# Keeping the low halves of the mixer weights in DRAM after the first chunk and reloading them into the ring for later chunks

A Trainium2 kernel in raw Bass, reviewed for correctness before it was run.

## The reference

~~~python
import jax, jax.numpy as jnp
from jax import lax
import numpy as np
D_MODEL = 1024
BATCH = 1
SEQ = 2048
DEPTH = 1
D_MIX = D_MODEL
D_POOL = D_MIX // 2
POOL_WINDOWS = (2, 4, 8, 16)
N_POOL_GROUPS = len(POOL_WINDOWS)
POOL_GROUP = D_POOL // N_POOL_GROUPS
D_CONV = D_MIX - D_POOL
CONV_WIDTH = 3
D_PROJ = D_POOL + 3 * D_CONV
N_EXPERTS = 16
N_EXPERT_GROUPS = 4
EXPERTS_PER_GROUP = N_EXPERTS // N_EXPERT_GROUPS
TOP_K = 2
D_EXPERT = D_MODEL // 2
EXPERT_BLOCK = 128
ALPHA = float((2 * DEPTH) ** 0.25)
BETA = float((8 * DEPTH) ** -0.25)
LN_EPS = 1e-5
kernel_name = "hybrid_pool_conv_grouped_moe_deepnorm"
def layer_norm(x, g, b):
    xf = x.astype(jnp.float32)
    mu = jnp.mean(xf, axis=-1, keepdims=True)
    xc = xf - mu
    var = jnp.mean(xc * xc, axis=-1, keepdims=True)
    return (xc * lax.rsqrt(var + LN_EPS) * g + b).astype(x.dtype)
def causal_multiscale_pool(v, pool_w, pool_scale):
    bsz, s, _ = v.shape
    vf = v.astype(jnp.float32)
    csum = jnp.cumsum(vf, axis=1)
    n_avail = jnp.arange(1, s + 1, dtype=jnp.float32)
    outs = []
    for g, win in enumerate(POOL_WINDOWS):
        sl = slice(g * POOL_GROUP, (g + 1) * POOL_GROUP)
        cg = csum[..., sl]
        prev = jnp.pad(cg, ((0, 0), (win, 0), (0, 0)))[:, :s]
        mean = (cg - prev) / jnp.minimum(n_avail, float(win))[None, :, None]
        outs.append(mean - vf[..., sl])
    pooled = jnp.stack(outs, axis=2).astype(v.dtype)
    mixed = jnp.einsum("bsgc,gcd->bsgd", pooled, pool_w).reshape(bsz, s, D_POOL)
    return mixed * pool_scale
def gated_short_conv(gate_b, gate_c, u, conv_w, conv_b):
    z = gate_c * u
    y = lax.conv_general_dilated(
        z, conv_w[:, None, :], window_strides=(1,), padding=[(CONV_WIDTH - 1, 0)],
        dimension_numbers=("NWC", "WIO", "NWC"), feature_group_count=D_CONV)
    return gate_b * (y + conv_b)
def hybrid_mixer(h, w_in, pool_w, pool_scale, conv_w, conv_b, w_out):
    proj = h @ w_in
    v = proj[..., :D_POOL]
    gb = proj[..., D_POOL:D_POOL + D_CONV]
    gc = proj[..., D_POOL + D_CONV:D_POOL + 2 * D_CONV]
    u = proj[..., D_POOL + 2 * D_CONV:]
    pool_out = causal_multiscale_pool(v, pool_w, pool_scale)
    conv_out = gated_short_conv(gb, gc, u, conv_w, conv_b)
    return jnp.concatenate([pool_out, conv_out], axis=-1) @ w_out
def grouped_moe(x, w_router, router_bias, w1, w3, w2):
    t, d = x.shape
    probs = jax.nn.softmax((x @ w_router).astype(jnp.float32), axis=-1)
    sel = probs + router_bias.astype(jnp.float32)
    grp_score = lax.top_k(sel.reshape(t, N_EXPERT_GROUPS, EXPERTS_PER_GROUP), 2)[0].sum(-1)
    gidx = jnp.argmax(grp_score, axis=-1)
    gmask = jnp.arange(N_EXPERT_GROUPS)[None, :] == gidx[:, None]
    emask = jnp.repeat(gmask, EXPERTS_PER_GROUP, axis=1)
    _, eidx = lax.top_k(jnp.where(emask, sel, -jnp.inf), TOP_K)
    gate = jnp.take_along_axis(probs, eidx, axis=-1)
    gate = gate / jnp.sum(gate, axis=-1, keepdims=True)
    m = t * TOP_K
    flat_e = eidx.reshape(m).astype(jnp.int32)
    flat_tok = jnp.arange(m, dtype=jnp.int32) // TOP_K
    order = jnp.argsort(flat_e, stable=True)
    e_sorted = flat_e[order]
    counts = jnp.bincount(flat_e, length=N_EXPERTS)
    starts = jnp.cumsum(counts) - counts
    padded = ((counts + EXPERT_BLOCK - 1) // EXPERT_BLOCK) * EXPERT_BLOCK
    pend = jnp.cumsum(padded)
    pstarts = pend - padded
    rank = jnp.arange(m, dtype=jnp.int32) - starts[e_sorted]
    dest_sorted = (pstarts[e_sorted] + rank).astype(jnp.int32)
    dest = jnp.zeros((m,), jnp.int32).at[order].set(dest_sorted)
    n_rows = ((m + EXPERT_BLOCK - 1) // EXPERT_BLOCK + N_EXPERTS) * EXPERT_BLOCK
    n_blocks = n_rows // EXPERT_BLOCK
    xbuf = jnp.zeros((n_rows, d), x.dtype).at[dest].set(x[flat_tok])
    blk_start = jnp.arange(n_blocks, dtype=jnp.int32) * EXPERT_BLOCK
    blk_e = jnp.minimum(jnp.searchsorted(pend, blk_start, side="right"), N_EXPERTS - 1)
    def expert_block(args):
        xb, e = args
        hid = jax.nn.silu(xb @ w1[e]) * (xb @ w3[e])
        return hid @ w2[e]
    ybuf = lax.map(expert_block, (xbuf.reshape(n_blocks, EXPERT_BLOCK, d), blk_e))
    ybuf = ybuf.reshape(n_rows, d)
    y = ybuf[dest].reshape(t, TOP_K, d) * gate[..., None].astype(x.dtype)
    return jnp.sum(y, axis=1)
def setup_inputs(seed: int = 0) -> dict:
    key = jax.random.key(seed)
    ks = jax.random.split(key, 20)
    f32 = jnp.float32
    nrm = lambda k, shape: jax.random.normal(k, shape, f32)
    return {
        "x": nrm(ks[0], (BATCH, SEQ, D_MODEL)),
        "ln_in_g": 1.0 + 0.02 * nrm(ks[1], (D_MODEL,)),
        "ln_in_b": 0.02 * nrm(ks[2], (D_MODEL,)),
        "w_in": nrm(ks[3], (DEPTH, D_MODEL, D_PROJ)) * D_MODEL ** -0.5,
        "pool_w": nrm(ks[4], (DEPTH, N_POOL_GROUPS, POOL_GROUP, POOL_GROUP)) * POOL_GROUP ** -0.5,
        "pool_scale": 1.0 + 0.1 * nrm(ks[5], (DEPTH, D_POOL)),
        "conv_w": nrm(ks[6], (DEPTH, CONV_WIDTH, D_CONV)) * CONV_WIDTH ** -0.5,
        "conv_b": 0.02 * nrm(ks[7], (DEPTH, D_CONV)),
        "w_out": nrm(ks[8], (DEPTH, D_MIX, D_MODEL)) * (D_MIX ** -0.5 * BETA),
        "ln1_g": 1.0 + 0.02 * nrm(ks[9], (DEPTH, D_MODEL)),
        "ln1_b": 0.02 * nrm(ks[10], (DEPTH, D_MODEL)),
        "w_router": nrm(ks[11], (D_MODEL, N_EXPERTS)) * D_MODEL ** -0.5,
        "router_bias": 0.01 * nrm(ks[12], (N_EXPERTS,)),
        "exp_w1": nrm(ks[13], (DEPTH, N_EXPERTS, D_MODEL, D_EXPERT)) * D_MODEL ** -0.5,
        "exp_w3": nrm(ks[14], (DEPTH, N_EXPERTS, D_MODEL, D_EXPERT)) * D_MODEL ** -0.5,
        "exp_w2": nrm(ks[15], (DEPTH, N_EXPERTS, D_EXPERT, D_MODEL)) * (D_EXPERT ** -0.5 * BETA),
        "ln2_g": 1.0 + 0.02 * nrm(ks[16], (DEPTH, D_MODEL)),
        "ln2_b": 0.02 * nrm(ks[17], (DEPTH, D_MODEL)),
    }
def reference(x, ln_in_g, ln_in_b, w_in, pool_w, pool_scale, conv_w, conv_b, w_out,
              ln1_g, ln1_b, w_router, router_bias, exp_w1, exp_w3, exp_w2, ln2_g, ln2_b):
    bsz, s, d = x.shape
    h = layer_norm(x, ln_in_g, ln_in_b)
    for l in range(DEPTH):
        mix = hybrid_mixer(h, w_in[l], pool_w[l], pool_scale[l], conv_w[l], conv_b[l], w_out[l])
        h = layer_norm(ALPHA * h + mix, ln1_g[l], ln1_b[l])
        ffn = grouped_moe(h.reshape(bsz * s, d), w_router, router_bias,
                          exp_w1[l], exp_w3[l], exp_w2[l]).reshape(bsz, s, d)
        h = layer_norm(ALPHA * h + ffn, ln2_g[l], ln2_b[l])
    return h
_drawn_inputs = setup_inputs
def setup_inputs(seed=0):
    import zlib
    import numpy as np
    out = dict(_drawn_inputs(seed))
    spreads = {}
    factors = {}
    for name, (base, spread) in spreads.items():
        noise = np.random.default_rng([zlib.crc32(name.encode()), seed]).standard_normal(out[name].shape)
        drawn = base * np.exp(spread * noise) if base else spread * noise
        out[name] = __import__('jax').numpy.asarray(drawn.astype(out[name].dtype))
    for name, factor in factors.items():
        out[name] = (out[name] * factor).astype(out[name].dtype)
    return out
~~~

## The kernel before

This version passed the check below.

Parts that the change does not touch are left out, as marked.

~~~python
from contextlib import ExitStack
import numpy as np
import concourse.bass as bass
import concourse.mybir as mybir
F32 = mybir.dt.float32
F32R = mybir.dt.float32r
F16 = mybir.dt.float16
I32 = mybir.dt.int32
U32 = mybir.dt.uint32
ACT = mybir.ActivationFunctionType
ALU = mybir.AluOpType
AX = mybir.AxisListType
P = 128
SEQ = 2048
D = 1024
KT = D // P
CHUNK = 512
NCH = SEQ // CHUNK
TPC = CHUNK // P
NT = SEQ // P
WINDOWS = (2, 4, 8, 16)
NG = len(WINDOWS)
HIST = 16
CONV_W = 3
NE = 16
NEG = 4
EPG = NE // NEG
DE = 512
FT = DE // P
ALPHA = float(2.0 ** 0.25)
EPS = 1e-5
UNIT = 2048
RING = 8
RING1 = 4
CU = 12
EU = 6
MU = NCH * CU
NB = 48
NBP = NB + 1
CAP = SEQ // P
COLS = NE * CAP
NONE = float(SEQ)
ROW = D + NE
ALIGN = 128
PHASE = 512
class Chain:
    def __init__(self, eng, sem):
        self.eng, self.sem, self.n = eng, sem, 0
    def mark(self, ins):
        ins.then_inc(self.sem, 1)
        self.n += 1
        return self.n
    def need(self, value):
        self.eng.wait_ge(self.sem, value)
    def link(self, ins):
        self.need(self.mark(ins))
def carry(eng, sem):
    eng.sem_inc(sem, 1)
def build(nc, x, ln_in_g, ln_in_b, w_in, pool_w, pool_scale, conv_w, conv_b, w_out, ln1_g, ln1_b,
          w_router, router_bias, exp_w1, exp_w3, exp_w2, ln2_g, ln2_b, out):
    h0_dram = nc.dram_tensor("h0_scratch", (SEQ, D), F32).ap()
    h1_dram = nc.dram_tensor("h1_scratch", (SEQ, ROW), F32).ap()
    sum_dram = nc.dram_tensor("sum_scratch", (SEQ, D), F32).ap()
    x_rows, out_rows = x[0], out[0]
    w_in_v = w_in[0].rearrange("(k p) (s g c) -> p k s g c", p=P, s=4, g=NG)
    w_out_v = w_out[0].rearrange("(a b r p) (n c) -> p b n a r c", p=P, a=2, b=2, n=2)
    w1_v = exp_w1[0].rearrange("(g i) (k p) f -> i g p k f", p=P, g=NEG)
    w3_v = exp_w3[0].rearrange("(g i) (k p) f -> i g p k f", p=P, g=NEG)
    w2_v = exp_w2[0].rearrange("(g i) (k p) n -> i g p k n", p=P, g=NEG)
    with ExitStack() as ctx:
        def sb(name, shape, dt=F32):
            return ctx.enter_context(nc.sbuf_tensor(name, shape, dt))
        def sem(name):
            return ctx.enter_context(nc.semaphore(name))
        def aligned(name, to):
            gap = (to - (nc.sbuf_base + 31) // 32 * 32) % PHASE
            if gap:
                sb(name, [P, gap // 4])
        ring_hi = sb("ring_hi", [P, RING, UNIT], F32R)
        ring_hi_end = nc.sbuf_base
        ring_at = ring_hi_end - 4 * RING * UNIT
        ring_lo = sb("ring_lo", [P, RING, UNIT], F32R)
        ring_lo_end = nc.sbuf_base
        stage = sb("stage", [P, 2, UNIT])
        ident = sb("ident", [P, P])
        iota_c = sb("iota_c", [P, COLS], F16)
        upper = sb("upper", [P, P], F16)
        ones = sb("ones", [P, P], F16)
        lists = sb("lists", [P, 2, COLS], F16)
        seen = sb("seen", [P, NE], F16)
        ids = sb("ids", [P, NT])
        bias_bc = sb("bias_bc", [P, NE])
        tri = sb("tri", [P, EPG, EPG])
        small = sb("small", [P, 64])
        small_at = nc.sbuf_base - 4 * 64
        stats = small[:, 0:12].rearrange("p (a b) -> p a b", a=2)
        mv, vareps, rstd, half = small[:, 12:14], small[:, 14:15], small[:, 15:16], small[:, 16:17]
        mv_1, vareps_1, rstd_1 = small[:, 28:30], small[:, 30:31], small[:, 31:32]
        gate_0, lack = small[:, 17:18], small[:, 18:19]
        more, step_2 = small[:, 19:20], small[:, 20:21]
        out_last = nc.alloc_sbuf_tensor_at("out_last", [P, 1], U32, offset=small_at + 4 * 40)
        gat_2 = nc.alloc_sbuf_tensor_at("gat_2", [P, 1], U32, offset=small_at + 4 * 32)
        gat_0 = nc.alloc_sbuf_tensor_at("gat_0", [P, 1], U32, offset=small_at + 4 * 24)
        ARENA = 15488
        aligned("arena_pad", ring_at)
        arena = sb("arena", [P, ARENA])
        arena_at = nc.sbuf_base - 4 * ARENA
        LOW = ARENA - (EU - 2) * UNIT
# ... lines 109 to 125 left out
        wr = m("wr", [P, KT, NE])
        assert m.at <= arena_at + 4 * (LOW + UNIT)
        g_in = m("g_in", [P, D])
        g_in_at = m.at - 4 * D
# ... lines 130 to 183 left out
        spare = within("g_in", 8 * D)
        last_r = Place(ring_hi_end - 4 * 2 * UNIT, ring_hi_end)
        rt = [Routing(0, within("h1t", 4 * D), within("sum_b", ext), within("sum_a", ext), within("h1t", 4 * D)),
              Routing(1, within("h1t", 4 * D), within("sum_b", ext), within("sum_a", ext), within("h1t", 4 * D)),
              Routing(2, within("h1t", 4 * D), spare, spare, spare),
              Routing(3, last_r, last_r, last_r, last_r)]
        r = last_r
        lo_7 = Place(ring_lo_end - 4 * UNIT, ring_lo_end)
        xg = lo_7("xg", [P, ROW])
        whole = lo_7("whole", [P, 2 * COLS], F16)
# ... lines 194 to 207 left out
        f_col = r("f_col", [P, NBP])
        xg_0 = Place(ring_hi_end - 4 * (RING - 5) * UNIT, ring_hi_end - 4 * (RING - EU) * UNIT)("xg_0", [P, ROW])
        e = Place(ring_lo_end - 4 * (RING - 5) * UNIT, ring_lo_end - 4 * (RING - EU) * UNIT)
        xt0_hi = e("xt0_hi", [P, KT, P], F32R)
        xt0_lo = e("xt0_lo", [P, KT, P], F32R)
        h1t_b = Place(ring_lo_end - 4 * 2 * UNIT, ring_lo_end)("h1t_b", [P, KT, P])
        raw = within("h1t", 4 * D)
        raw_i = raw("raw_i", [P, COLS])
# ... lines 216 to 235 left out
        table = e("table", [P, 3, NBP], I32)
        gate = e("gate", [P, NBP])
        gat_now = e("gat_now", [P, 1], U32)
        nblocks = e("nblocks", [P, 3], I32)
        stage_x = Place(arena_at + 4 * LOW, arena_at + 4 * ARENA)("stage_x", [P, EU - 2, UNIT])
        def staged(j):
            return stage[:, j:j + 1, :] if j < 2 else stage_x[:, (j - 1) % 4:(j - 1) % 4 + 1, :]
        e = Place(ring_hi_end - 4 * (RING - EU) * UNIT, ring_hi_end)
        g_2 = e("g_2", [P, D])
        b_2 = e("b_2", [P, D])
        rrow = e("rrow", [P, D])
        nrow = e("nrow", [P, D])
        e = Place(ring_lo_end - 4 * (RING - EU) * UNIT, ring_lo_end)
        arow = e("arow", [P, D])
        orow = e("orow", [P, D])
        acc = [ctx.enter_context(nc.psum_tensor(f"acc{i}", [P, 512], F32)) for i in range(4)]
        aux = ctx.enter_context(nc.psum_tensor("aux", [P, 512], F32))
        tp = [ctx.enter_context(nc.psum_tensor(f"tp{i}", [P, 4, P], F32)) for i in range(2)]
        logits = ctx.enter_context(nc.psum_tensor("logits", [P, 512], F32))
        first_banks = [tp, [a[:].rearrange("p (q t) -> p q t", t=P) for a in acc[2:4]], tp,
                       [a[:].rearrange("p (q t) -> p q t", t=P) for a in (aux, logits)]]
        x0_banks = [aux[:].rearrange("p (q t) -> p q t", t=P), acc[2][:].rearrange("p (q t) -> p q t", t=P)]
        hid_0 = tp[0]
        last_banks = [tp, [a[:].rearrange("p (q t) -> p q t", t=P) for a in acc[0:2]]]
        ht_v = [a[:, RING1:RING1 + 2, :].rearrange("p u (k t) -> p (u k) t", t=CHUNK) for a in (ring_hi, ring_lo)]
        mix_v = [a[:, RING1 + 2:RING, :].rearrange("p u (k t) -> p (u k) t", t=CHUNK) for a in (ring_hi, ring_lo)]
        s_gin = sem("ln_in_g_loaded")
        s_bin = sem("ln_in_b_loaded")
        s_const = sem("const_loaded")
        s_cset = sem("const_set")
        s_pw = sem("pool_w_split")
        s_stage = [sem(f"stage{j}_in") for j in range(EU)]
        s_hi = sem("unit_hi")
        s_hi0 = sem("first_unit_half_hi")
        s_lo0 = sem("first_unit_half_lo")
        s_lo = sem("unit_lo")
        s_used = sem("unit_used")
        s_ehi = [sem(f"{n}_hi") for n in ("w1", "w3", "w2")]
        s_elo = [sem(f"{n}_lo") for n in ("w1", "w3", "w2")]
        s_x0 = [sem(f"x_first{t}") for t in range(TPC)]
        s_x = [sem("x_in0"), sem("x_in1")]
        s_h = sem("h_rows")
        s_h0out = [sem(f"h0_out{t}") for t in range(TPC)]
        s_tr = sem("h_transposed")
        s_trhi = sem("h_t_hi")
        s_trlo = sem("h_t_lo")
        s_sec = [sem(f"sec_{n}") for n in ("c", "u", "v", "b")]
        s_cv = sem("conv_rows")
        s_free = [sem(f"sec_{n}_free") for n in ("c", "u", "v")] + [s_cv]
        s_z = sem("z_ready")
        s_zt = sem("conv_last_tap")
        s_pool = sem("pooled")
        s_pohi = sem("pooled_hi_done")
        s_polo = sem("pooled_lo_done")
        s_pm = sem("pool_mapped")
        s_pmhi = sem("pool_mix_hi")
        s_cvhi = sem("conv_mix_hi")
        s_mix = sem("mix_lo")
        s_out = sem("out_acc")
        s_res = sem("res_taken")
        s_hres = [sem(f"hres_in{t}") for t in range(TPC)]
        s_ve = sem("var_eps")
        s_rstd = sem("rstd_ready")
        s_h1 = sem("h1_rows")
        s_h1out = [sem(f"h1_out{t}") for t in range(TPC)]
        s_ah = sem("alpha_h1")
        s_ahout = [sem(f"alpha_h1_out{t}") for t in range(TPC)]
        s_h1t = sem("h1_transposed")
        s_h1tc = sem("h1_t_copied")
        s_log = sem("logits_done")
        s_dve = sem("dve_chain")
        s_pool_c = sem("pool_chain")
        s_dve_past = sem("dve_past")
# ... lines 309 to 348 left out
        s_on = sem("out_index")
        s_plist = sem("columns_ready")
        s_seq = sem("block_indices")
        s_gcol = sem("gate_copied")
        s_fg = sem("ln2_in")
        s_fst = sem("final_stats")
        s_fve = sem("final_var_eps")
        s_fr = sem("final_rstd")
        s_fm = sem("final_scaled")
        s_fn = sem("final_normed")
        s_fo = sem("final_rows")
        s_store = sem("stored")
        N_SET = 7
        block = ctx.enter_context(nc.Block())
        def bc(ap, n=P):
            return ap.rearrange("(a d) -> a d", a=1).to_broadcast([n, ap.shape[0]])
        N_CONST = 8
        @block.sync
        def _(sp):
            def load_mixer(j):
                if j < 8:
                    s0 = 2 if j % 2 == 0 else 0
                    dst = stage[:, j % 2, :].rearrange("p (k s c) -> p k s c", k=KT, s=2)
                    for i in range(2):
                        sp.dma_start(dst[:, :, i], w_in_v[:, :, s0 + i, j // 2, :]).then_inc(s_stage[j % 2], 16)
                else:
                    n, b = divmod(j - 8, 2)
                    dst = stage[:, j % 2, :].rearrange("p (a r c) -> p a r c", a=2, r=2)
                    for i in range(2):
                        sp.dma_start(dst[:, i], w_out_v[:, b, n, i]).then_inc(s_stage[j % 2], 16)
            def x_first(t):
                sp.dma_start(hres[:, t, :], x_rows[t * P:(t + 1) * P, :]).then_inc(s_x0[t], 16)
            x_first(0)
            x_first(1)
            sp.dma_start(g_in[:], bc(ln_in_g)).then_inc(s_gin, 16)
            sp.dma_start(b_in[:], bc(ln_in_b)).then_inc(s_bin, 16)
            for j in range(CU):
                if j >= 2:
                    sp.wait_ge(s_lo, j - 1)
                load_mixer(j)
                if j < 2:
                    x_first(j + 2)
            for c in range(1, NCH):
                for j in range(CU):
                    sp.wait_ge(s_lo, c * CU + j - 1)
                    load_mixer(j)
            def load_expert(ex, j):
                v = (w1_v, w3_v, w2_v)[j // 2]
                kts = v.shape[3] // 2
                src = v[ex // NEG, ex % NEG, :, (j % 2) * kts:(j % 2 + 1) * kts, :]
                dst = staged(j)[:, 0, :].rearrange("p (k c) -> p k c", k=kts)
                sp.dma_start(dst, src).then_inc(s_stage[j], 16)
            for j in (0, 1, 4, 2, 3, 5):
                if j < 2:
                    sp.wait_ge(s_lo, MU - 1 + j)
                elif j == 4:
                    sp.wait_ge(s_mix, 2 * NCH * NG)
                    sp.wait_ge(s_pmhi, NCH * NG)
                elif j == 5:
                    sp.wait_ge(s_taken, NCH - 1)
                    sp.wait_ge(s_gout, 16 * (NCH - 1))
                load_expert(0, j)
            for ex in range(1, NE):
                for j in range(EU):
                    if ex == 1 and j == 2:
                        sp.wait_ge(s_gat, 32)
                    sp.wait_ge(s_elo[j // 2], (ex - 1) * 2 + j % 2 + 1)
                    load_expert(ex, j)
        @block.tensor
        def _(pe):
            def three(dst, w_hi, w_lo, x_hi, x_lo, start, stop):
                nc.tensor.matmul(dst, w_hi, x_hi, start=start, stop=False)
                nc.tensor.matmul(dst, w_hi, x_lo, start=False, stop=False)
                return nc.tensor.matmul(dst, w_lo, x_hi, start=False, stop=stop)
            def unit_cols(slot, lo, n):
                return [a[:, slot, lo:lo + n] for a in (ring_hi, ring_lo)]
            def section(slot, which, bank, cols=slice(0, CHUNK), ks=range(KT)):
                for k in ks:
                    w = unit_cols(slot, (2 * k + which) * P, P)
                    mm = three(acc[bank][:, cols], *w, ht_v[0][:, k, cols], ht_v[1][:, k, cols], k == 0, k == KT - 1)
                return mm
            def first_units():
                for h in range(2):
                    pe.wait_ge(s_trlo, 4 * h + 4)
                    cols = slice(h * 2 * P, (h + 1) * 2 * P)
                    for j in range(2):
                        for which in range(2):
                            bank = 2 * j + which
                            if h == 0 and bank == 0:
                                pe.wait_ge(s_lo0, 1)
                            else:
                                pe.wait_ge(s_lo, j + 1)
                            section(j, which, bank, cols, range(KT // 2))
                            if h == 0 and bank == 3:
                                tr_tile(0, 3)
                            pe.wait_ge(s_lo, j + 1)
                            mm = section(j, which, bank, cols, range(KT // 2, KT))
                            if h == 1:
                                mm.then_inc(s_sec[bank], 1)
                            elif bank == 2:
                                tr_tile(0, 2)
            def transpose_tile(rows, sem_out, banks=tp):
                for b in range(2):
                    for q in range(4):
                        k = 4 * b + q
                        mm = nc.tensor.transpose(banks[b][:, q, :], rows[:, k * P:(k + 1) * P], ident[:])
                    mm.then_inc(sem_out, 1)
            def tr_tile(c, t):
                pe.wait_ge(s_h, c * TPC + t + 1)
                if not (isinstance(c, int) and c == 0 and t < 2):
                    pe.wait_ge(s_trlo, (c * TPC + (2 if c == 0 else t)) * 2)
# ... lines 460 to 486 left out
            LAST = NCH - 1
# ... lines 488 to 514 left out
            def h1_last(t, k):
                mm = nc.tensor.transpose(last_banks[t % 2][k // 4][:, k % 4, :], hres[:, t, k * P:(k + 1) * P], ident[:])
                if k % 4 == 3:
                    mm.then_inc(s_h1t, 1)
            def route_last(t, k):
                if k % 4 == 0:
                    pe.wait_ge(s_h1tc, (LAST * TPC + t) * 2 + k // 4 + 1)
                tile = LAST * TPC + t
                mm = nc.tensor.matmul(logits[:, tile * NE:(tile + 1) * NE], (h1t, h1t_b)[t % 2][:, k, :], wr[:, k, :],
                                      start=(k == 0), stop=(k == KT - 1))
                if k == KT - 1:
                    mm.then_inc(s_log, 1)
            def first_count():
                pe.wait_ge(s_hot, 2 * LAST)
                pe.wait_ge(s_seen, LAST)
                nc.tensor.matmul(counts[:, 0:1], ones[:], seen[:, 0:1], start=True, stop=True).then_inc(s_cnt0, 1)
            def second_column():
                pe.wait_ge(s_hot2, 1)
                for t in range(TPC):
                    mm = nc.tensor.matmul(second, rt[LAST].hot_r[:, 0, t, :], col_2[:, t:t + 1],
                                          start=t == 0, stop=t == TPC - 1)
                mm.then_inc(s_lst2, 1)
            def list_tiles(c):
                if c == LAST:
                    pe.wait_ge(s_xtlo, 2)
                for k in range(2):
                    pe.wait_ge(s_hot, 2 * c + k + 1)
                    for t in range(TPC):
                        mm = nc.tensor.matmul(aux[:, k * COLS:(k + 1) * COLS], rt[c].hot_r[:, k, t, :],
                                              rt[c].hot_c[:, k, t, :], start=t == 0, stop=t == TPC - 1)
                mm.then_inc(s_lst, 1)
            def chunk(c, first, last):
                if first:
                    first_units()
                for j in range(2 if first else 0, 8):
                    g = j // 2
                    pe.wait_ge(s_lo, c * CU + j + 1)
                    if j == 0:
                        pe.wait_ge(s_trlo, (c + 1) * TPC * 2)
                    slot = j % RING1
                    for which in range(2):
                        sct = (j % 2) * 2 + which
                        if g == 0 and not first:
                            pe.wait_ge(s_res, c * 2 * TPC - TPC + sct + 1)
                        if g > 0:
                            pe.wait_ge(s_free[sct], c * NG + g)
                        section(slot, which, sct).then_inc(s_sec[sct], 1)
                    if j == 0 and c >= 2:
                        list_tiles(c - 2)
                    if j % 2 == 0 and g > 0:
                        pool_map(c, g - 1)
                    if not first:
                        if 3 <= j < 7:
                            route_tile(c - 1, j - 3)
                        if 2 <= j < 6:
                            h1_tile(c - 1, j - 2)
                def half(j, t, n, b):
                    for a in range(2):
                        for q in range(2):
                            k = 4 * a + 2 * b + q
                            w = [mix_v[i][:, k, t * P:(t + 1) * P] for i in range(2)]
                            xs = unit_cols(j % RING1, (2 * a + q) * 512, 512)
                            mm = three(acc[t][:], *w, *xs, b == 0 and a == 0 and q == 0, b == 1 and a == 1 and q == 1)
                    if b == 1:
                        mm.then_inc(s_out, 1)
                    return mm
                for j in range(8, 10 if last else CU):
                    n, b = divmod(j - 8, 2)
                    if j == 8:
                        if not last:
                            tr_tile(c + 1, 0)
                        pe.wait_ge(s_mix, (c * NG + 3) * 2)
                    if j == 9:
                        pe.wait_ge(s_mix, (c * NG + 4) * 2)
                    pe.wait_ge(s_lo, c * CU + j + 1)
                    for t in range(TPC):
                        if j == 8:
                            pe.wait_ge(s_free[t], (c + 1) * NG)
                        if j == 10:
                            pe.wait_ge(s_res, c * 2 * TPC + t + 1)
                        mm = half(j, t, n, b)
                        if j == 8 and t == 1:
                            pool_map(c, 3)
                        if last and j == 9 and t == 0:
                            ranks(c - 1)
                        if j == 11 and t == 1 and c >= 1:
                            ranks(c - 1)
                    if b == 0:
                        mm.then_inc(s_used, 1)
                    if last and j == 9:
                        list_tiles(c - 1)
                    if not last and j < CU - 1:
                        tr_tile(c + 1, j - 7)
                if last:
                    pe.wait_ge(s_lo, c * CU + CU)
                    for t in range(TPC):
                        pe.wait_ge(s_res, c * 2 * TPC + t + 1)
                        half(10, t, 1, 0)
                        if t == 1:
                            first_count()
                        if t == TPC - 1:
                            pe.wait_ge(s_res, c * 2 * TPC + TPC + 3)
                            pe.wait_ge(s_taken, c)
                            pe.wait_ge(s_gat, 16)
                            transpose_tile(xg_0[:, 0:D], s_xt, x0_banks)
                            h1_ready(0)
                            for k in range(KT):
                                h1_last(0, k)
                        half(11, t, 1, 1)
            pe.wait_ge(s_cset, 1)
            for t in range(2):
                tr_tile(0, t)
            chunk(0, True, False)
            for c in range(1, NCH - 1):
                chunk(c, False, False)
            chunk(LAST, False, True)
            def x_tile(b):
                pe.wait_ge(s_gat, b * 16 + 16)
                if not (isinstance(b, int) and b == 1):
                    pe.wait_ge(s_xtlo, b * 2)
                transpose_tile(xg[:, 0:D], s_xt)
            def up_first(k):
                if k % 4 == 0:
                    pe.wait_ge(s_elo[0], k // 4 + 1)
                return three(acc[3][:], xt0_hi[:, k, :], xt0_lo[:, k, :], *unit_cols(k // 4, k % 4 * 512, 512),
                             k == 0, k == KT - 1)
            def up_second(k):
                if k % 4 == 0:
                    pe.wait_ge(s_elo[1], k // 4 + 1)
                return three(acc[1][:], xt0_hi[:, k, :], xt0_lo[:, k, :], *unit_cols(2 + k // 4, k % 4 * 512, 512),
                             k == 0, k == KT - 1)
# ... lines 646 to 757 left out
        def _(act):
            def split_hi(slot_in, landed, slot):
                act.wait_ge(s_stage[slot_in], landed)
                nc.scalar.copy(ring_hi[:, slot:slot + 1, :], staged(slot_in)).then_inc(s_hi, 1)
            def split_hi_expert(ex, j):
                act.wait_ge(s_stage[j], (ex + 1) * 16 + (MU // 2 * 32 if j < 2 else 0))
                nc.scalar.copy(ring_hi[:, j:j + 1, :], staged(j)).then_inc(s_ehi[j // 2], 1)
            def unit_ahead(c, j, last):
                ja = j + RING1 - 1
                if ja >= CU and last:
                    return
                slot_in = ja % 2
                landed = (c * (CU // 2) + (ja // 2) + 1) * 32
                if not (isinstance(c, int) and c == 0 and j == 0):
                    if j == 0:
# ... lines 773 to 778 left out
                    else:
                        act.wait_ge(s_used, c * 2 + (1 if j == 9 else 2))
                split_hi(slot_in, landed, ja % RING1)
            def tr_hi(c, t):
                for b in range(2):
# ... lines 784 to 821 left out
            def chunk(c, first, last):
                for j in range(CU):
                    if j == 9:
                        pool_mix_hi(c, 3)
# ... lines 826 to 874 left out
            act.wait_ge(s_stage[0], 32)
            nc.scalar.copy(ring_hi[:, 0, 0:UNIT // 2], stage[:, 0, 0:UNIT // 2]).then_inc(s_hi0, 1)
            tr_hi(0, 1)
            nc.scalar.copy(ring_hi[:, 0, UNIT // 2:], stage[:, 0, UNIT // 2:]).then_inc(s_hi, 1)
            split_hi(1, 32, 1)
            load_consts()
# ... lines 881 to 968 left out
                        units_hi(e_of, 2)
            for t in range(TPC):
                act.wait_ge(s_ahout[t], 16 * NCH)
            silu(0)
            hid_hi(0)
            gate_col(1, 0)
            x_hi(1)
            silu(1)
            act.wait_ge(s_tab, 1)
            turn(1, True)
            nb = act.value_load(nblocks[0:1, 0:1], min_val=NE + 1, max_val=NB)
            nb1 = act.value_load(nblocks[0:1, 1:2], min_val=NE, max_val=NB - 1)
            with act.Fori(2, nb1) as b:
                turn(b, False)
            ended = act.value_load(table[0:1, 1, bass.ds(nb1 - 1, 1)], min_val=0, max_val=1)
            hid_hi(nb1 - 1)
            silu(nb1)
            nb2 = act.value_load(nblocks[0:1, 2:3], min_val=NE - 1, max_val=NB - 2)
            final_scale(nb2)
            act.wait_ge(s_htr, nb)
            nc.scalar.copy(xt_hi[:, 0:FT, :], aux[:].rearrange("p (k t) -> p k t", t=P)).then_inc(s_hthi, 1)
            act.wait_ge(s_w2, nb)
            carry(act, s_act_past)
            with act.If(ended > 0):
                units_hi(NE - 1, 2)
            final_scale(nb1)
        @block.vector
        def _(dve):
            ch = Chain(dve, s_dve)
            V = nc.vector
            def split_lo(slot_in, count, slot):
                dve.wait_ge(s_hi, count)
                hi, lo = (a[:, slot:slot + 1, :] for a in (ring_hi, ring_lo))
                V.tensor_tensor(lo, staged(slot_in), hi.bitcast(F32), ALU.subtract).then_inc(s_lo, 1)
            def unit_ahead(c, j, last):
                ja = j + RING1 - 1
                if ja >= CU and last:
                    return
                split_lo(ja % 2, c * CU + ja + 1, ja % RING1)
            def norm_stats(rows, mv=mv, vareps=vareps):
                V.bn_stats(stats[:, 0, :], rows[:, 0:512])
                ch.link(V.bn_stats(stats[:, 1, :], rows[:, 512:1024]))
                carry(dve, s_dve_past)
                ch.link(V.bn_aggr(mv[:], stats[:].rearrange("p a b -> p (a b)")))
                V.tensor_scalar(vareps[:], mv[:, 1:2], EPS, None, ALU.add).then_inc(s_ve, 1)
            def norm_rows(n, rows, g, b, done, mv=mv, rstd=rstd):
                ch.link(V.scalar_tensor_tensor(out=rows, in0=rows, scalar=mv[:, 0:1], in1=g, op0=ALU.subtract, op1=ALU.mult))
                dve.wait_ge(s_rstd, n + 1)
                if isinstance(n, int) and n == 0:
                    dve.wait_ge(s_bin, 16)
                V.scalar_tensor_tensor(out=rows, in0=rows, scalar=rstd[:], in1=b, op0=ALU.mult, op1=ALU.add).then_inc(done, 1)
            def ln_h(c, t, n):
                if isinstance(c, int) and c == 0:
                    rows = hres[:, t, :]
                    dve.wait_ge(s_x0[t], 16)
                else:
                    rows = hrow[:, t % 2, :]
                    dve.wait_ge(s_x[t % 2], ((c - 1) * 2 + t // 2 + 1) * 16)
                norm_stats(rows)
                norm_rows(n, rows, g_in[:], b_in[:], s_h)
            def ln_h1(c, t, n):
                rows = hres[:, t, :]
                dve.wait_ge(s_res, c * 2 * TPC + TPC + t + 1)
                norm_stats(rows)
                norm_rows(n, rows, g_1[:], b_1[:], s_h1)
            def tr_lo(c, t):
                for b in range(2):
                    dve.wait_ge(s_trhi, (c * TPC + t) * 2 + b + 1)
                    cols = (slice(None), slice(4 * b, 4 * b + 4), slice(t * P, (t + 1) * P))
                    bank = first_banks[t] if isinstance(c, int) and c == 0 else tp
                    V.tensor_tensor(ht_v[1][cols], bank[b][:], ht_v[0][cols].bitcast(F32), ALU.subtract)\
                        .then_inc(s_trlo, 1)
            def z_rows(c, g):
                dve.wait_ge(s_sec[0], c * NG + g + 1)
                dve.wait_ge(s_free[1], c * NG + g + 1)
# ... lines 1044 to 1103 left out
            def first_expert_lo(j):
                dve.wait_ge(s_ehi[j // 2], j % 2 + 1)
                V.tensor_tensor(ring_lo[:, j:j + 1, :], staged(j), ring_hi[:, j:j + 1, :].bitcast(F32),
                                ALU.subtract).then_inc(s_elo[j // 2], 1)
            def red(out, a, op):
# ... lines 1109 to 1209 left out
            def chunk(c, first, last):
                n = [TPC if first else (c - 1) * 8 + 2 * TPC]
                def nth():
                    n[0] = n[0] + 1
                    return n[0] - 1
                for j in range(CU):
                    if j == 10:
                        for t in range(TPC):
# ... lines 1218 to 1305 left out
            dve.wait_ge(s_hi0, 1)
            V.tensor_tensor(ring_lo[:, 0, 0:UNIT // 2], stage[:, 0, 0:UNIT // 2], ring_hi[:, 0, 0:UNIT // 2].bitcast(F32),
                            ALU.subtract).then_inc(s_lo0, 1)
            tr_lo(0, 1)
            dve.wait_ge(s_hi, 1)
            V.tensor_tensor(ring_lo[:, 0, UNIT // 2:], stage[:, 0, UNIT // 2:], ring_hi[:, 0, UNIT // 2:].bitcast(F32),
                            ALU.subtract).then_inc(s_lo, 1)
            dve.wait_ge(s_x0[2], 16)
            norm_stats(hres[:, 2, :])
# ... lines 1315 to 1321 left out
            for g, w in enumerate(WINDOWS):
                ins = V.tensor_scalar(edge[:, g, :], edge[:, g, :], float(w), None, ALU.min)
            ch.link(ins)
            ch.link(V.reciprocal(edge[:], edge[:]))
# ... lines 1326 to 1372 left out
            x_lo(1)
            V.tensor_tensor(by_col[:, :, 0], whole[:, 0:COLS], whole[:, COLS:], ALU.min)
            V.tensor_copy(by_col[:, :, 1], whole[:, 0:COLS])
            V.tensor_copy(by_col[:, :, 2], whole[:, COLS:]).then_inc(s_plist, 1)
# ... lines 1377 to 1379 left out
            ch.link(red(f_e[:], tb_a[:], ALU.add))
            ch.link(V.tensor_scalar(f_e[:], f_e[:], float(NE - 1), None, ALU.min))
            ch.mark(V.tensor_copy(table[:, 0, :], f_e[:, 0:NBP]))
            tt(f_next[:], f_e[:, 0:NBP], f_e[:, 1:], ALU.not_equal)
# ... lines 1384 to 1388 left out
            ch.link(V.tensor_tensor_scan(f_col[:], f_same[:], f_step[:], 0.0, ALU.mult, ALU.add))
            ch.mark(V.tensor_scalar(table[:, 2, 1:NBP], f_col[:, 0:NBP - 1], float(COLS - 1), None, ALU.min))
            ch.mark(V.memset(table[:, 2, 0:1], 0))
            ch.mark(V.tensor_copy(nblocks[:, 0:1], end[:, NE - 1:NE]))
# ... lines 1393 to 1396 left out
            def units_lo(ex, w, halves=(0, 1)):
                for h in halves:
                    j = 2 * w + h
                    dve.wait_ge(s_ehi[w], ex * 2 + h + 1)
                    V.tensor_tensor(ring_lo[:, j:j + 1, :], staged(j), ring_hi[:, j:j + 1, :].bitcast(F32),
                                    ALU.subtract).then_inc(s_elo[w], 1)
            def final_sums(b):
# ... lines 1404 to 1502 left out
        def _(pool):
            G = nc.gpsimd
# ... lines 1505 to 1599 left out
            G.indirect_dma_start(xg_0[:], None, h1_dram[0:(NCH - 1) * CHUNK, :],
                                 bass.IndirectOffsetOnAxis(ap=gat_0[:, 0:1], axis=0),
                                 bounds_check=(NCH - 1) * CHUNK - 1, oob_is_err=False).then_inc(s_gat, 16)
            for t in range(TPC):
# ... lines 1604 to 1619 left out
            def gather_sums(b):
# ... lines 1621 to 1624 left out
                carry(pool, s_pool_past)
                G.indirect_dma_start(srow[:], None, sum_dram, bass.IndirectOffsetOnAxis(ap=sum_now[:, 0:1], axis=0),
                                     bounds_check=SEQ - 1, oob_is_err=False).then_inc(s_sgat, 16)
            def index_put(b):
# ... lines 1629 to 1632 left out
            def put_sums(b):
                pool.wait_ge(s_pn, b + 1)
                pool.wait_ge(s_y, b + 2)
                carry(pool, s_pool_past)
                G.indirect_dma_start(sum_dram, bass.IndirectOffsetOnAxis(ap=put_now[:, 0:1], axis=0), rrow[:], None,
                                     bounds_check=SEQ - 1, oob_is_err=False).then_inc(s_put, 16)
            def final_root(b):
                pool.wait_ge(s_fve, b + 1)
                G.tensor_tensor(frstd[:], fve[:], half[:], ALU.pow).then_inc(s_fr, 1)
            def final_put(b, n_on):
# ... lines 1643 to 1650 left out
                carry(pool, s_pool_past)
                G.indirect_dma_start(out_rows, bass.IndirectOffsetOnAxis(ap=out_now[:, 0:1], axis=0), orow[:], None,
                                     bounds_check=SEQ - 1, oob_is_err=False).then_inc(s_store, 16)
            def index_rows(b):
# ... lines 1655 to 1660 left out
            def gather_rows(b):
# ... lines 1662 to 1666 left out
                index = gat_2 if isinstance(b, int) and b == 2 else gat_now
                G.indirect_dma_start(xg[:], None, h1_dram, bass.IndirectOffsetOnAxis(ap=index[:, 0:1], axis=0),
                                     bounds_check=SEQ - 1, oob_is_err=False).then_inc(s_gat, 16)
            def gather_last(b):
# ... lines 1671 to 1675 left out
                carry(pool, s_pool_past)
                G.indirect_dma_start(xg[:, 0:D], None, sum_dram, bass.IndirectOffsetOnAxis(ap=sum_now[:, 0:1], axis=0),
                                     bounds_check=SEQ - 1, oob_is_err=False).then_inc(s_sgat, 16)
            def block_end(b, rows):
# ... lines 1680 to 1697 left out
            def last_end(b):
# ... lines 1699 to 1701 left out
                carry(pool, s_pool_past)
                G.indirect_dma_start(out_rows, bass.IndirectOffsetOnAxis(ap=out_last[:, 0:1], axis=0), arow[:], None,
                                     bounds_check=SEQ - 1, oob_is_err=False).then_inc(s_store, 16)
            pool.sem_inc(s_y, 1)
# ... lines 1706 to 1734 left out
_INS = ["x", "ln_in_g", "ln_in_b", "w_in", "pool_w", "pool_scale", "conv_w", "conv_b", "w_out", "ln1_g", "ln1_b",
        "w_router", "router_bias", "exp_w1", "exp_w3", "exp_w2", "ln2_g", "ln2_b"]
def kernel(**inputs):
# ... lines 1738 to 1741 left out
    for name in _INS:
        a = np.ascontiguousarray(inputs[name])
        arrays[f"in_{name}"] = a
        args.append(nc.dram_tensor(f"in_{name}", a.shape, mybir.dt.from_np(a.dtype), kind="ExternalInput").ap())
    out = nc.dram_tensor("out", (1, SEQ, D), F32, kind="ExternalOutput").ap()
# ... lines 1747 to 1750 left out
~~~

## The change

The twelve mixer weight units are the same in all four chunks, yet the Vector engine recomputed each unit's low half (`staged - hi`) in every chunk. This version computes the low halves once, in chunk 0, and stores each one to `lo_scratch`. For units 12 to 47 the sync queue loads them back into `ring_lo` once the Scalar engine has written that unit's high half. This takes 36 large subtractions off the Vector engine. Staging slots are then released by `s_hi` rather than `s_lo`, and TensorE waits for `s_hi` and `s_back`.

~~~diff
--- before.py
+++ after.py
@@ -66,8 +66,9 @@
     w_out_v = w_out[0].rearrange("(a b r p) (n c) -> p b n a r c", p=P, a=2, b=2, n=2)
     w1_v = exp_w1[0].rearrange("(g i) (k p) f -> i g p k f", p=P, g=NEG)
     w3_v = exp_w3[0].rearrange("(g i) (k p) f -> i g p k f", p=P, g=NEG)
     w2_v = exp_w2[0].rearrange("(g i) (k p) n -> i g p k n", p=P, g=NEG)
+    lo_dram = nc.dram_tensor("lo_scratch", (CU, P, UNIT), F32).ap()
     with ExitStack() as ctx:
         def sb(name, shape, dt=F32):
             return ctx.enter_context(nc.sbuf_tensor(name, shape, dt))
         def sem(name):
@@ -268,8 +269,10 @@
         s_hi = sem("unit_hi")
         s_hi0 = sem("first_unit_half_hi")
         s_lo0 = sem("first_unit_half_lo")
         s_lo = sem("unit_lo")
+        s_kept = sem("unit_lo_stored")
+        s_back = sem("unit_lo_loaded")
         s_used = sem("unit_used")
         s_ehi = [sem(f"{n}_hi") for n in ("w1", "w3", "w2")]
         s_elo = [sem(f"{n}_lo") for n in ("w1", "w3", "w2")]
         s_x0 = [sem(f"x_first{t}") for t in range(TPC)]
@@ -381,27 +384,43 @@
             x_first(0)
             x_first(1)
             sp.dma_start(g_in[:], bc(ln_in_g)).then_inc(s_gin, 16)
             sp.dma_start(b_in[:], bc(ln_in_b)).then_inc(s_bin, 16)
+            def keep_lo(u):
+                sp.dma_start(lo_dram[u], ring_lo[:, u % RING1, :].bitcast(F32)).then_inc(s_kept, 16)
+            def back_lo(u):
+                if u < 2 * CU:
+                    sp.wait_ge(s_kept, 16 * min(u - RING1 + 1, CU))
+                sp.dma_start(ring_lo[:, u % RING1, :].bitcast(F32), lo_dram[u % CU]).then_inc(s_back, 16)
             for j in range(CU):
                 if j >= 2:
                     sp.wait_ge(s_lo, j - 1)
                 load_mixer(j)
                 if j < 2:
                     x_first(j + 2)
-            for c in range(1, NCH):
-                for j in range(CU):
-                    sp.wait_ge(s_lo, c * CU + j - 1)
-                    load_mixer(j)
+                else:
+                    keep_lo(j - 2)
+            for u in range(CU, MU):
+                if u < CU + 2:
+                    sp.wait_ge(s_lo, u - 1)
+                    load_mixer(u % CU)
+                    keep_lo(u - 2)
+                else:
+                    sp.wait_ge(s_hi, u - 1)
+                    load_mixer(u % CU)
+                    back_lo(u - 2)
+            for u in range(MU, MU + 2):
+                sp.wait_ge(s_hi, u - 1)
+                back_lo(u - 2)
             def load_expert(ex, j):
                 v = (w1_v, w3_v, w2_v)[j // 2]
                 kts = v.shape[3] // 2
                 src = v[ex // NEG, ex % NEG, :, (j % 2) * kts:(j % 2 + 1) * kts, :]
                 dst = staged(j)[:, 0, :].rearrange("p (k c) -> p k c", k=kts)
                 sp.dma_start(dst, src).then_inc(s_stage[j], 16)
             for j in (0, 1, 4, 2, 3, 5):
                 if j < 2:
-                    sp.wait_ge(s_lo, MU - 1 + j)
+                    sp.wait_ge(s_hi, MU - 1 + j)
                 elif j == 4:
                     sp.wait_ge(s_mix, 2 * NCH * NG)
                     sp.wait_ge(s_pmhi, NCH * NG)
                 elif j == 5:
@@ -419,8 +438,14 @@
             def three(dst, w_hi, w_lo, x_hi, x_lo, start, stop):
                 nc.tensor.matmul(dst, w_hi, x_hi, start=start, stop=False)
                 nc.tensor.matmul(dst, w_hi, x_lo, start=False, stop=False)
                 return nc.tensor.matmul(dst, w_lo, x_hi, start=False, stop=stop)
+            def unit_split(u):
+                if u < CU:
+                    pe.wait_ge(s_lo, u + 1)
+                else:
+                    pe.wait_ge(s_hi, u + 1)
+                    pe.wait_ge(s_back, 16 * (u - CU + 1))
             def unit_cols(slot, lo, n):
                 return [a[:, slot, lo:lo + n] for a in (ring_hi, ring_lo)]
             def section(slot, which, bank, cols=slice(0, CHUNK), ks=range(KT)):
                 for k in ks:
@@ -547,9 +572,9 @@
                 if first:
                     first_units()
                 for j in range(2 if first else 0, 8):
                     g = j // 2
-                    pe.wait_ge(s_lo, c * CU + j + 1)
+                    unit_split(c * CU + j)
                     if j == 0:
                         pe.wait_ge(s_trlo, (c + 1) * TPC * 2)
                     slot = j % RING1
                     for which in range(2):
@@ -585,9 +610,9 @@
                             tr_tile(c + 1, 0)
                         pe.wait_ge(s_mix, (c * NG + 3) * 2)
                     if j == 9:
                         pe.wait_ge(s_mix, (c * NG + 4) * 2)
-                    pe.wait_ge(s_lo, c * CU + j + 1)
+                    unit_split(c * CU + j)
                     for t in range(TPC):
                         if j == 8:
                             pe.wait_ge(s_free[t], (c + 1) * NG)
                         if j == 10:
@@ -605,9 +630,10 @@
                         list_tiles(c - 1)
                     if not last and j < CU - 1:
                         tr_tile(c + 1, j - 7)
                 if last:
-                    pe.wait_ge(s_lo, c * CU + CU)
+                    unit_split(c * CU + CU - 2)
+                    unit_split(c * CU + CU - 1)
                     for t in range(TPC):
                         pe.wait_ge(s_res, c * 2 * TPC + t + 1)
                         half(10, t, 1, 0)
                         if t == 1:
@@ -1001,10 +1027,12 @@
                 hi, lo = (a[:, slot:slot + 1, :] for a in (ring_hi, ring_lo))
                 V.tensor_tensor(lo, staged(slot_in), hi.bitcast(F32), ALU.subtract).then_inc(s_lo, 1)
             def unit_ahead(c, j, last):
                 ja = j + RING1 - 1
-                if ja >= CU and last:
+                if c * CU + ja >= CU:
                     return
+                if ja >= RING1:
+                    dve.wait_ge(s_kept, 16 * (ja - RING1 + 1))
                 split_lo(ja % 2, c * CU + ja + 1, ja % RING1)
             def norm_stats(rows, mv=mv, vareps=vareps):
                 V.bn_stats(stats[:, 0, :], rows[:, 0:512])
                 ch.link(V.bn_stats(stats[:, 1, :], rows[:, 512:1024]))
~~~

## The check

The check is the build for the chip, then a run in the instruction-level simulator with its race detector on. The run must end, and the outputs must be finite and agree with the reference within bounds. The ways it can end:

A. it passes
B. a data race: two accesses to the same memory (SBUF, PSUM or DRAM) that nothing orders, a PSUM bank conflict among them
C. a semaphore race: a wait that different increments can meet, or an increment or clear that is not ordered with a wait and can change what the wait sees
D. deadlock or hang: instructions wait on each other for ever, whether the build finds the cycle, the simulator stops, or the run times out
E. NaN or inf turns up in an output or on the way
F. wrong values: finite, but they differ from the reference by more than the check allows
G. a read of memory that was never written or still holds another tile's data, or an access out of bounds
H. the build refuses the kernel: no space, an operand or instruction that the hardware rules do not allow, or a check of the builder such as low-precision accumulation
I. the chip stops the program with an error

## The review, before the run

**Semaphores shared by DMAs in flight (highest risk).** `s_kept` is raised by 12 stores and `s_back` by 36 loads, and both are waited on at intermediate values.

- **`s_kept` on VectorE.** Before `split_lo` of unit 4, VectorE runs `dve.wait_ge(s_kept, 16 * (ja - RING1 + 1))`, which is 16.
  - By then units 0 to 3 have raised `s_lo` to 4. SP waits only on `s_lo >= j - 1`, so it may already have issued `keep_lo(0)` to `keep_lo(3)`.
  - None of these four stores waits on `s_kept`, so the count of 16 by itself does not say that it came from `keep_lo(0)`.
  - The same holds for ja = 5 to 11.
- **`s_kept` on SP.** `back_lo(12)` waits for `16 * 9`, but `keep_lo(9)`, `keep_lo(10)` and `keep_lo(11)` were issued before it. Only from u = 15 does the wait reach the full 192, where it is unambiguous.
- **`s_back` on TensorE.** `pe.wait_ge(s_back, 16 * (u - CU + 1))` asks for 16 at unit 12.
  - The four-slot ring lets ACT finish the high halves of units 12, 13 and 14 while TensorE is on unit 11. `back_lo(12)`, `back_lo(13)` and `back_lo(14)` can then be in flight together.
  - The count of 16 does not identify unit 12, and this repeats for nearly every later unit.

The Trainium skill's DMA page says completion is not FIFO per issuing engine and asks for one semaphore per in-flight slot. The visible older code keeps to that: `s_stage[j]`, `s_x[0..1]`, `s_hres[t]`, `s_h0out[t]`, `s_ahout[t]`. The two new semaphores are one per stream. A strict detector should report waits that different increments can meet. If it treats one queue as ordered, this objection falls away.

**Ordering, supposing the counts name the right DMA.**
- `keep_lo(u)` is issued after `s_lo >= u + 1`, so it reads a finished slot. Safe.
- Overwriting slot u%4 by unit u+4 waits for `16 * (u + 1)`. The arithmetic is right.
- `back_lo(u)` follows `s_hi >= u + 1`. ACT writes that high slot only after TensorE finished unit u-4, and each `three()` reads both halves, so the low slot is free too.
- `lo_dram[u % CU]` is covered by the `s_kept` count for u < 24, and by SP program order afterwards.
- Stage reuse: u = 12 and 13 still wait on `s_lo` at 11 and 12. From u = 14 only ACT reads the slot, and `s_hi >= u - 1` frees it. Expert loads wait for 47 and 48. Safe.

**Counts.** There are 10 + 2 stores, so `s_kept` ends at 192. There are 34 + 2 loads, so `s_back` ends at 576, which is TensorE's wait for unit 47. `s_lo` now stops at 12, and every changed wait agrees with that. A wait on a larger `s_lo` in the lines left out would hang.

**Deadlock.** hi(u) needs load(u), which needs hi(u-2). `back_lo(u)` needs hi(u), which needs TensorE done with u-4. There is no cycle. VectorE's `s_kept` wait needs only a store gated on an earlier `s_lo`.

**Lost implicit ordering.** `s_lo` used to tie TensorE and SP to VectorE progress in chunks 1 to 3, and `split_lo` tied VectorE to ACT. The visible PSUM users have their own waits (`s_res`, `s_free`, `s_trlo`, `s_mix`). The left-out parts could have leaned on the old chain, which would show as a data race.

**Dtypes and build.** The DMAs use `.bitcast(F32)` on `ring_lo`, and `lo_dram` is F32, so HWDGE performs no cast. The bytes were already rounded when VectorE wrote F32R, so values are preserved. A builder rule that an F32R matmul operand must be written as F32R would refuse this, but nothing shown states one.

**Shapes and initialisation.** `lo_dram[u]` and `ring_lo[:, u % RING1, :]` are both [128, 2048]. Every DRAM slab is stored before it is loaded. Safe.

**Least trusted place:** the intermediate waits on `s_kept` and `s_back`, first reached at VectorE's wait for 16 before unit 4.

A 0.16, B 0.12, C 0.58, D 0.04, E 0.01, F 0.01, G 0.01, H 0.06, I 0.01

Forecast: C.

## The result

The version failed with a semaphore race.

~~~text
SemaphoreRace: PE (I-1465) waits for semaphore $116 unit_lo_loaded >= 16, which can be met by SP (I-297) (incremented it to 16) and also by SP (I-307) (incremented it to 48): on hardware the wait may pass after either.
~~~

## The repair

A later version passed the same check. Against the failing version:

~~~diff
--- before.py
+++ after.py
@@ -264,20 +264,20 @@
         s_bin = sem("ln_in_b_loaded")
         s_const = sem("const_loaded")
         s_cset = sem("const_set")
         s_pw = sem("pool_w_split")
         s_stage = [sem(f"stage{j}_in") for j in range(EU)]
         s_hi = sem("unit_hi")
         s_hi0 = sem("first_unit_half_hi")
         s_lo0 = sem("first_unit_half_lo")
         s_lo = sem("unit_lo")
-        s_kept = sem("unit_lo_stored")
-        s_back = sem("unit_lo_loaded")
+        s_kept = [sem(f"slot{i}_lo_stored") for i in range(RING1)]
+        s_back = [sem(f"slot{i}_lo_loaded") for i in range(RING1)]
         s_used = sem("unit_used")
         s_ehi = [sem(f"{n}_hi") for n in ("w1", "w3", "w2")]
         s_elo = [sem(f"{n}_lo") for n in ("w1", "w3", "w2")]
         s_x0 = [sem(f"x_first{t}") for t in range(TPC)]
         s_x = [sem("x_in0"), sem("x_in1")]
         s_h = sem("h_rows")
         s_h0out = [sem(f"h0_out{t}") for t in range(TPC)]
         s_tr = sem("h_transposed")
         s_trhi = sem("h_t_hi")
@@ -380,23 +380,23 @@
                     for i in range(2):
                         sp.dma_start(dst[:, i], w_out_v[:, b, n, i]).then_inc(s_stage[j % 2], 16)
             def x_first(t):
                 sp.dma_start(hres[:, t, :], x_rows[t * P:(t + 1) * P, :]).then_inc(s_x0[t], 16)
             x_first(0)
             x_first(1)
             sp.dma_start(g_in[:], bc(ln_in_g)).then_inc(s_gin, 16)
             sp.dma_start(b_in[:], bc(ln_in_b)).then_inc(s_bin, 16)
             def keep_lo(u):
-                sp.dma_start(lo_dram[u], ring_lo[:, u % RING1, :].bitcast(F32)).then_inc(s_kept, 16)
+                sp.dma_start(lo_dram[u], ring_lo[:, u % RING1, :].bitcast(F32)).then_inc(s_kept[u % RING1], 16)
             def back_lo(u):
-                if u < 2 * CU:
-                    sp.wait_ge(s_kept, 16 * min(u - RING1 + 1, CU))
-                sp.dma_start(ring_lo[:, u % RING1, :].bitcast(F32), lo_dram[u % CU]).then_inc(s_back, 16)
+                if u < CU + RING1:
+                    sp.wait_ge(s_kept[u % RING1], 16 * (CU // RING1))
+                sp.dma_start(ring_lo[:, u % RING1, :].bitcast(F32), lo_dram[u % CU]).then_inc(s_back[u % RING1], 16)
             for j in range(CU):
                 if j >= 2:
                     sp.wait_ge(s_lo, j - 1)
                 load_mixer(j)
                 if j < 2:
                     x_first(j + 2)
                 else:
                     keep_lo(j - 2)
             for u in range(CU, MU):
@@ -438,19 +438,19 @@
             def three(dst, w_hi, w_lo, x_hi, x_lo, start, stop):
                 nc.tensor.matmul(dst, w_hi, x_hi, start=start, stop=False)
                 nc.tensor.matmul(dst, w_hi, x_lo, start=False, stop=False)
                 return nc.tensor.matmul(dst, w_lo, x_hi, start=False, stop=stop)
             def unit_split(u):
                 if u < CU:
                     pe.wait_ge(s_lo, u + 1)
                 else:
                     pe.wait_ge(s_hi, u + 1)
-                    pe.wait_ge(s_back, 16 * (u - CU + 1))
+                    pe.wait_ge(s_back[u % RING1], 16 * ((u - CU) // RING1 + 1))
             def unit_cols(slot, lo, n):
                 return [a[:, slot, lo:lo + n] for a in (ring_hi, ring_lo)]
             def section(slot, which, bank, cols=slice(0, CHUNK), ks=range(KT)):
                 for k in ks:
                     w = unit_cols(slot, (2 * k + which) * P, P)
                     mm = three(acc[bank][:, cols], *w, ht_v[0][:, k, cols], ht_v[1][:, k, cols], k == 0, k == KT - 1)
                 return mm
             def first_units():
                 for h in range(2):
@@ -1025,19 +1025,19 @@
             def split_lo(slot_in, count, slot):
                 dve.wait_ge(s_hi, count)
                 hi, lo = (a[:, slot:slot + 1, :] for a in (ring_hi, ring_lo))
                 V.tensor_tensor(lo, staged(slot_in), hi.bitcast(F32), ALU.subtract).then_inc(s_lo, 1)
             def unit_ahead(c, j, last):
                 ja = j + RING1 - 1
                 if c * CU + ja >= CU:
                     return
                 if ja >= RING1:
-                    dve.wait_ge(s_kept, 16 * (ja - RING1 + 1))
+                    dve.wait_ge(s_kept[ja % RING1], 16 * (ja // RING1))
                 split_lo(ja % 2, c * CU + ja + 1, ja % RING1)
             def norm_stats(rows, mv=mv, vareps=vareps):
                 V.bn_stats(stats[:, 0, :], rows[:, 0:512])
                 ch.link(V.bn_stats(stats[:, 1, :], rows[:, 512:1024]))
                 carry(dve, s_dve_past)
                 ch.link(V.bn_aggr(mv[:], stats[:].rearrange("p a b -> p (a b)")))
                 V.tensor_scalar(vareps[:], mv[:, 1:2], EPS, None, ALU.add).then_inc(s_ve, 1)
             def norm_rows(n, rows, g, b, done, mv=mv, rstd=rstd):
                 ch.link(V.scalar_tensor_tensor(out=rows, in0=rows, scalar=mv[:, 0:1], in1=g, op0=ALU.subtract, op1=ALU.mult))
~~~

## Why

The cause is one semaphore for a stream of loads, waited on at intermediate counts. Every `back_lo(u)` ends in `.then_inc(s_back, 16)`, and TensorE's `unit_split` runs `pe.wait_ge(s_back, 16 * (u - CU + 1))`. For u = 12, the first unit that takes this branch, the wait asks for 16. That number means "some 16 increments have arrived", not "unit 12 has arrived".

More than one load can be in flight at that wait.

- SP issues `back_lo(14)` in the trip u = 16, after `sp.wait_ge(s_hi, u - 1)`, which is 15.
- High half 14 goes into slot 2, which unit 10 held. The visible ACT branch waits `s_used` to `c * 2 + (1 if j == 9 else 2)`, and TensorE raises that semaphore at j = 8 and j = 10.
- High half 14 can therefore be ready while TensorE is still on unit 11. Its wait for unit 12 comes later in its code.
- Nothing makes SP hold back `back_lo(13)` or `back_lo(14)` until TensorE has passed the wait for unit 12.

The message fits this count. In each of the trips u = 14, 15 and 16, SP emits five instructions: the `s_hi` wait, two DMAs from `load_mixer`, the `s_kept` wait and the load. If I-297 is `back_lo(12)` and numbers run consecutively, I-307 is ten later, which is `back_lo(14)`. The values 16 and 48 agree, being one and three increments of 16. Early engine completions of the later loads can fill the count before `back_lo(12)` has fully landed, so its own 16 increments are not the only ones that can meet the wait for 16.

The repair gives each ring slot its own semaphore. The lines that remove the reported race are the `s_back` list, `.then_inc(s_back[u % RING1], 16)` and `pe.wait_ge(s_back[u % RING1], 16 * ((u - CU) // RING1 + 1))`.

The next load on the same semaphore is `back_lo(u + 4)`. It needs high half u + 4, which needs TensorE to have finished unit u, and so to have passed the wait for unit u. At most one load per semaphore is then in flight at a wait. Each slot gets nine loads, and the last waits ask for 144. This cures the fault: the count now names one DMA.

The `s_kept` lines make the same change on the store side. VectorE's old wait for 16 before unit 4 could come when `keep_lo(0)` to `keep_lo(3)` were all issued, and the old `back_lo(12)` waited for 144 out of a possible 192.

With one semaphore per slot, `keep_lo(u + 4)` follows `split_lo` of unit u + 4, which follows the wait on that slot's earlier store. SP waits for 48, all three stores of the slot. The condition `u < CU + RING1` is enough because `CU` is a multiple of `RING1`, so one full wait per slot covers its later reads too.

Two things stay open. Why the message names the increments to 16 and 48 and not the one to 32 is not shown. Nor is any run shown in which TensorE read a stale slot.

## On a chip

It could do harm: the DMA page says completion is not FIFO per issuing engine, and that two DMAs in flight on one semaphore were seen on trn2 to let a wait pass before the first had fully landed. Here TensorE could multiply by parts of unit 8's low half, still in slot 0, in place of unit 12's. No chip run of this kernel is shown, and whether the error would exceed the check's bounds is not known.

## The review in hindsight

The forecast was right, and so was the place. The deciding step was to ask how many loads could be in flight at one intermediate count: "`back_lo(12)`, `back_lo(13)` and `back_lo(14)` can then be in flight together. The count of 16 does not identify unit 12". The tool named that wait and, by the instruction count, the first and third of those loads.

Two points need care. The review held the pattern to be "first reached at VectorE's wait for 16 before unit 4", but the message names TensorE's wait on `unit_lo_loaded`; no run shows that the checker objects to `s_kept`.

It also said "The visible older code keeps to that". The older `s_gat` takes the gathers into `xg_0` and `xg` on one semaphore, with waits at 16, 32 and `b * 16 + 16`, and that version passed. Many DMAs sharing one semaphore is therefore not a fault by itself.

## What to carry to other kernels

When a change adds a DMA stream with a running semaphore count, take each wait below the final count and ask which later DMAs on that semaphore may already be issued. Use one semaphore per in-flight slot, and check that the next DMA on it is issued only after the wait for the last one has passed. Issuing the DMAs from one queue is no substitute, because completion need not follow issue order.
